# Group-loop reordering across Pool, ScalarE, VectorE and TensorE: dilated-branch rotation placement, GLA square staging through PSUM, softmax-weight order, mean-matmul wait

A Trainium2 kernel in raw Bass, reviewed for correctness before it was run.

## The reference

~~~python
import math
import jax, jax.numpy as jnp
from jax import lax
import numpy as np
D_MODEL = 1024
BATCH = 1
SEQ = 512
DEPTH = 2
ROPE_THETA = 10000.0
NORM_EPS = 1e-6
BRANCH_W = D_MODEL // 2
N_BRANCH = 3
GLA_HEADS = 4
GLA_DV = BRANCH_W // GLA_HEADS
GLA_DK = GLA_DV // 2
GLA_RANK = 16
GLA_TAU = 16.0
GLA_CHUNK = 64
GLA_QK_W = GLA_HEADS * GLA_DK
DIFF_HEADS = 4
DIFF_D = BRANCH_W // (2 * DIFF_HEADS)
DIFF_QK_W = DIFF_HEADS * 2 * DIFF_D
DIFF_QBLOCK = 128
DIL_HEADS = 8
DIL_HD = BRANCH_W // DIL_HEADS
DIL_W = DIL_HEADS * DIL_HD
DIL_PATTERNS = ((128, 1), (512, 4), (2048, 16))
DIL_QBLOCK = 64
IN_SPLITS = (
    GLA_QK_W, GLA_QK_W, BRANCH_W, BRANCH_W, GLA_RANK, GLA_RANK,
    DIFF_QK_W, DIFF_QK_W, BRANCH_W, BRANCH_W,
    DIL_W, DIL_W, BRANCH_W, BRANCH_W,
    N_BRANCH * D_MODEL,
)
IN_COLS = sum(IN_SPLITS)
kernel_name = "hybrid_gla_diff_dilated_encoder"
def rms_norm(x, g):
    xf = x.astype(jnp.float32)
    y = xf * lax.rsqrt(jnp.mean(xf * xf, axis=-1, keepdims=True) + NORM_EPS)
    return (y * g.astype(jnp.float32)).astype(x.dtype)
def rope_tables(seq, dim):
    inv = 1.0 / (ROPE_THETA ** (jnp.arange(0, dim, 2, dtype=jnp.float32) / dim))
    ang = jnp.arange(seq, dtype=jnp.float32)[:, None] * inv[None, :]
    return jnp.cos(ang), jnp.sin(ang)
def apply_rope(x, cos, sin):
    x1, x2 = jnp.split(x.astype(jnp.float32), 2, axis=-1)
    return jnp.concatenate([x1 * cos - x2 * sin, x2 * cos + x1 * sin], axis=-1).astype(x.dtype)
def split_points():
    pts, acc = [], 0
    for s in IN_SPLITS[:-1]:
        acc += s
        pts.append(acc)
    return pts
def gla_one_direction(q, k, v, log_a):
    B, H, S, DK = q.shape
    DV = v.shape[-1]
    C = GLA_CHUNK
    N = S // C
    q = q.reshape(B, H, N, C, DK)
    k = k.reshape(B, H, N, C, DK)
    v = v.reshape(B, H, N, C, DV)
    b = jnp.cumsum(log_a.reshape(B, H, N, C, DK), axis=3)
    b_last = b[:, :, :, -1:, :]
    q_hat = q * jnp.exp(b)
    k_hat = k * jnp.exp(-b)
    tri = jnp.tril(jnp.ones((C, C), dtype=bool))
    att = jnp.where(tri, jnp.einsum('bhncd,bhnjd->bhncj', q_hat, k_hat), 0.0)
    o_intra = jnp.einsum('bhncj,bhnje->bhnce', att, v)
    k_end = k * jnp.exp(b_last - b)
    upd = jnp.einsum('bhncd,bhnce->nbhde', k_end, v)
    decay = jnp.moveaxis(jnp.exp(b_last[:, :, :, 0, :]), 2, 0)[..., None]
    def step(state, inp):
        d, u = inp
        return d * state + u, state
    _, s_in = lax.scan(step, jnp.zeros((B, H, DK, DV), q.dtype), (decay, upd))
    o_inter = jnp.einsum('bhncd,nbhde->bhnce', q_hat, s_in)
    return (o_intra + o_inter).reshape(B, H, S, DV)
def diff_attention(q, k, v, lam):
    B, H, _, S, d = q.shape
    nb = S // DIFF_QBLOCK
    qb = jnp.moveaxis(q.reshape(B, H, 2, nb, DIFF_QBLOCK, d), 3, 0)
    scale = d ** -0.5
    def block(qblk):
        s = jnp.einsum('bhtqd,bhtkd->bhtqk', qblk, k, preferred_element_type=jnp.float32) * scale
        p = jax.nn.softmax(s, axis=-1)
        w = p[:, :, 0] - lam * p[:, :, 1]
        return jnp.einsum('bhqk,bhke->bhqe', w.astype(v.dtype), v)
    o = lax.map(block, qb)
    return jnp.moveaxis(o, 0, 2).reshape(B, H, S, 2 * d)
def dilated_window_attention(q, k, v, dilation, half):
    B, H, S, hd = q.shape
    Sr = S // dilation
    bq = math.gcd(DIL_QBLOCK, Sr)
    nb = Sr // bq
    L = bq + 2 * half
    def to_classes(t):
        return t.reshape(B, H, Sr, dilation, hd).transpose(0, 1, 3, 2, 4)
    qc, kc, vc = to_classes(q), to_classes(k), to_classes(v)
    pad = ((0, 0), (0, 0), (0, 0), (half, half), (0, 0))
    kp = jnp.pad(kc, pad)
    vp = jnp.pad(vc, pad)
    idx = (jnp.arange(nb) * bq)[:, None] + jnp.arange(L)[None, :]
    kb = kp[:, :, :, idx, :]
    vb = vp[:, :, :, idx, :]
    qb = qc.reshape(B, H, dilation, nb, bq, hd)
    s = jnp.einsum('bhrnqd,bhrnld->bhrnql', qb, kb, preferred_element_type=jnp.float32) * (hd ** -0.5)
    rel = jnp.arange(L)[None, :] - half - jnp.arange(bq)[:, None]
    src = idx[:, None, :] - half
    valid = (jnp.abs(rel) <= half)[None] & (src >= 0) & (src < Sr)
    s = jnp.where(valid, s, -1e30)
    lse = jax.nn.logsumexp(s, axis=-1)
    p = jnp.exp(s - lse[..., None])
    o = jnp.einsum('bhrnql,bhrnld->bhrnqd', p.astype(v.dtype), vb)
    o = o.reshape(B, H, dilation, Sr, hd).transpose(0, 1, 3, 2, 4).reshape(B, H, S, hd)
    lse = lse.reshape(B, H, dilation, Sr).transpose(0, 1, 3, 2).reshape(B, H, S)
    return o, lse
def hybrid_layer(x, layer, cos_b, sin_b, cos_c, sin_c, norm_g, w_in, gla_gate_up, gla_gate_b,
                 gla_norm_g, diff_lambda, diff_norm_g, w_branch, w_out):
    B, S, _ = x.shape
    f32 = jnp.float32
    h = rms_norm(x, norm_g)
    proj = jnp.einsum('bsd,dc->bsc', h, w_in)
    (a_q, a_k, a_v, a_g, a_lf, a_lb,
     b_q, b_k, b_v, b_g,
     c_q, c_k, c_v, c_g, merge) = jnp.split(proj, split_points(), axis=-1)
    def heads(t, n):
        return t.reshape(B, S, n, -1).transpose(0, 2, 1, 3)
    qa = heads(a_q, GLA_HEADS).astype(f32) * (GLA_DK ** -0.5)
    ka = heads(a_k, GLA_HEADS).astype(f32)
    va = heads(a_v, GLA_HEADS).astype(f32)
    la_f = heads(jax.nn.log_sigmoid((a_lf @ gla_gate_up[0] + gla_gate_b[0]).astype(f32)) / GLA_TAU, GLA_HEADS)
    la_b = heads(jax.nn.log_sigmoid((a_lb @ gla_gate_up[1] + gla_gate_b[1]).astype(f32)) / GLA_TAU, GLA_HEADS)
    flip = lambda t: jnp.flip(t, axis=2)
    o_a = gla_one_direction(qa, ka, va, la_f) + flip(gla_one_direction(flip(qa), flip(ka), flip(va), flip(la_b)))
    o_a = rms_norm(o_a.transpose(0, 2, 1, 3), gla_norm_g).reshape(B, S, BRANCH_W).astype(x.dtype)
    y_a = o_a * jax.nn.silu(a_g)
    qb = apply_rope(b_q.reshape(B, S, DIFF_HEADS, 2, DIFF_D).transpose(0, 2, 3, 1, 4), cos_b, sin_b)
    kb = apply_rope(b_k.reshape(B, S, DIFF_HEADS, 2, DIFF_D).transpose(0, 2, 3, 1, 4), cos_b, sin_b)
    vb = heads(b_v, DIFF_HEADS)
    lam_init = 0.8 - 0.6 * math.exp(-0.3 * layer)
    dl = diff_lambda.astype(f32)
    lam = jnp.exp(jnp.sum(dl[0] * dl[1])) - jnp.exp(jnp.sum(dl[2] * dl[3])) + lam_init
    o_b = diff_attention(qb, kb, vb, lam)
    o_b = rms_norm(o_b.transpose(0, 2, 1, 3), diff_norm_g) * (1.0 - lam_init)
    y_b = o_b.reshape(B, S, BRANCH_W).astype(x.dtype) * jax.nn.silu(b_g)
    qc = apply_rope(heads(c_q, DIL_HEADS), cos_c, sin_c)
    kc = apply_rope(heads(c_k, DIL_HEADS), cos_c, sin_c)
    vc = heads(c_v, DIL_HEADS)
    outs, lses = [], []
    for window, dil in DIL_PATTERNS:
        o_g, lse_g = dilated_window_attention(qc, kc, vc, dil, window // (2 * dil))
        outs.append(o_g)
        lses.append(lse_g)
    wts = jax.nn.softmax(jnp.stack(lses, axis=0), axis=0)
    o_c = jnp.einsum('gbhs,gbhsd->bhsd', wts, jnp.stack(outs, axis=0).astype(f32))
    y_c = o_c.transpose(0, 2, 1, 3).reshape(B, S, BRANCH_W).astype(x.dtype) * jax.nn.silu(c_g)
    y = jnp.stack([y_a, y_b, y_c], axis=2)
    z = jnp.einsum('bsgw,gwd->bsgd', y, w_branch)
    gates = jax.nn.sigmoid(merge.reshape(B, S, N_BRANCH, D_MODEL))
    mixed = jnp.sum(gates * z, axis=2)
    return x + jnp.einsum('bsd,de->bse', mixed, w_out)
def setup_inputs(seed: int = 0) -> dict:
    key = jax.random.key(seed)
    ks = jax.random.split(key, 12)
    nrm = jax.random.normal
    return {
        "x": nrm(ks[0], (BATCH, SEQ, D_MODEL), jnp.float32),
        "norm_g": 1.0 + 0.02 * nrm(ks[1], (DEPTH, D_MODEL), jnp.float32),
        "w_in": nrm(ks[2], (DEPTH, D_MODEL, IN_COLS), jnp.float32) * D_MODEL ** -0.5,
        "gla_gate_up": nrm(ks[3], (DEPTH, 2, GLA_RANK, GLA_QK_W), jnp.float32) * GLA_RANK ** -0.5,
        "gla_gate_b": 0.02 * nrm(ks[4], (DEPTH, 2, GLA_QK_W), jnp.float32),
        "gla_norm_g": 1.0 + 0.02 * nrm(ks[5], (DEPTH, GLA_DV), jnp.float32),
        "diff_lambda": 0.1 * nrm(ks[6], (DEPTH, 4, DIFF_D), jnp.float32),
        "diff_norm_g": 1.0 + 0.02 * nrm(ks[7], (DEPTH, 2 * DIFF_D), jnp.float32),
        "w_branch": nrm(ks[8], (DEPTH, N_BRANCH, BRANCH_W, D_MODEL), jnp.float32) * BRANCH_W ** -0.5,
        "w_out": nrm(ks[9], (DEPTH, D_MODEL, D_MODEL), jnp.float32) * D_MODEL ** -0.5,
        "final_norm_g": 1.0 + 0.02 * nrm(ks[10], (D_MODEL,), jnp.float32),
    }
def reference(x, norm_g, w_in, gla_gate_up, gla_gate_b, gla_norm_g, diff_lambda, diff_norm_g,
              w_branch, w_out, final_norm_g):
    S = x.shape[1]
    cos_b, sin_b = rope_tables(S, DIFF_D)
    cos_c, sin_c = rope_tables(S, DIL_HD)
    for layer in range(DEPTH):
        x = hybrid_layer(x, layer, cos_b, sin_b, cos_c, sin_c, norm_g[layer], w_in[layer],
                         gla_gate_up[layer], gla_gate_b[layer], gla_norm_g[layer],
                         diff_lambda[layer], diff_norm_g[layer], w_branch[layer], w_out[layer])
    return rms_norm(x, final_norm_g)
_drawn_inputs = setup_inputs
def setup_inputs(seed=0):
    import zlib
    import numpy as np
    out = dict(_drawn_inputs(seed))
    spreads = {}
    factors = {'gla_gate_b': 8.0, 'gla_norm_g': 6.054, 'diff_norm_g': 8.0, 'final_norm_g': 2.918}
    for name, (base, spread) in spreads.items():
        noise = np.random.default_rng([zlib.crc32(name.encode()), seed]).standard_normal(out[name].shape)
        drawn = base * np.exp(spread * noise) if base else spread * noise
        out[name] = __import__('jax').numpy.asarray(drawn.astype(out[name].dtype))
    for name, factor in factors.items():
        out[name] = (out[name] * factor).astype(out[name].dtype)
    return out
~~~

## The kernel before

This version passed the check below.

Parts that the change does not touch are left out, as marked.

~~~python
import math
from contextlib import ExitStack
import numpy as np
import concourse.bass as bass
from concourse import mybir
F32 = mybir.dt.float32
F32R = mybir.dt.float32r
U32 = mybir.dt.uint32
ACT = mybir.ActivationFunctionType
ALU = mybir.AluOpType
AX_X = mybir.AxisListType.X
P = 128
DEPTH, S, D = 2, 512, 1024
KT = D // P
QB = S // P
NG = 4
DK, DV = 64, 128
RANK = 16
CH = 64
NC = S // CH
HD = 64
THETA, EPS = 10000.0, 1e-6
PATTERNS = ((128, 1), (512, 4), (2048, 16))
TAU = 16.0
TILES = ["v0", "v1", "v2", "v3", "a", "bq", "bk", "cq", "ck", "ag", "bg", "cg", "m0", "m1", "m2", "m3", "m4", "m5"]
NT = len(TILES)
T = {name: n for n, name in enumerate(TILES)}
UNIT_TILES = TILES[4:]
GU = 3 + len(UNIT_TILES)
ROWS_LAYER = 1 + NG * GU + 12 + 8
BRANCH_ROW, OUT_ROW = 1 + NG * GU, 1 + NG * GU + 12
RAW = 3
LOADS_FIRST = [len([n for n in range(4) if (n + 1) % RAW == s]) for s in range(RAW)]
LOADS_GROUP = [len(range(s, GU, RAW)) for s in range(RAW)]
LOADS_LAYER = [LOADS_FIRST[s] + NG * LOADS_GROUP[s] + len([c for c in range(3, 20) if (c + 2) % RAW == s]) for s in range(RAW)]
assert sum(LOADS_LAYER) == ROWS_LAYER
SLOT = [1, 2, 0, 3, 0, 1, 2, 3, 0, 1, 2, 3, 0, 1, 2, 0, 3]
VALUES = ["bv", "cv", "av"]
assert len(SLOT) == GU and (GU - 3) % RAW == 2
SPLIT = 4
OUT_SLOT = [3, 1, 2, 0]
BRANCH_SLOTS = 3
LAYER_TILES = 1 + NG * NT + 24 + 8
BRANCH_TILE, OUT_TILE = 1 + NG * NT, 1 + NG * NT + 24
FILLERS = ["cg", "m0", "m1", "m2", "m3", "m4", "m5"]
BY_DVE = ["ag", "bg", "cg"]
BY_ACT = [n for n in TILES if n not in BY_DVE]
C_NG, C_GA, C_GD, C_DL, C_LI, NPAR = 0, 8, 9, 10, 266, 268
# ... lines 49 to 77 left out
def freed_by(u):
    return 4 if u < 3 else T[UNIT_TILES[u - 3]] + 1
def q_of(n, head):
    return 6 * n + head
# ... lines 82 to 87 left out
def build(nc, x_d, w_d, par_d, up_d, fin_d, cos_d, sin_d, lmask_d, cmask_d, gmask_d, ident_d, out_d, gate_d, xkeep_d):
    with ExitStack() as ctx:
        def sb(name, shape, dt=F32):
            return ctx.enter_context(nc.sbuf_tensor(name, shape, dt))
        def bank(name):
            return ctx.enter_context(nc.psum_tensor(name, [P, S], F32))
        def sig(name, per, credit=0):
            return Signal(ctx.enter_context(nc.semaphore(name)), per, credit)
# ... lines 96 to 107 left out
        up = sb("up", [P, P + 1])
        sc = sb("sc", [P, 8])
        with nc.sbuf_tensor("group", [P, 3 * NG, S], F32) as group:
            pass
        yl = sb("yl", [P, 3 * NG, S], F32R)
        v = group[:, 0:3, :].rearrange("p a s -> p (a s)").rearrange("p (b c) -> p b c", b=QB)
        sg = group[:, 3:6, :]
        cum = group[:, 6, :]
        rest = group[:, 7, :]
# ... lines 117 to 120 left out
        junk = rr[:, 1, 0:HD]
        sqa, sqb = rest, cum
        sq_high, sq_low = yl[:, 8, :], yl[:, 9, :]
        low = sb("low", [2 * RANK, S])
        total = sb("total", [P, NC])
# ... lines 126 to 149 left out
        turn = [bank("turn0"), bank("turn1")]
        obank, mbank = bank("obank"), bank("mbank")
        zbanks = score + turn + [obank, mbank]
        s_x = [sig(f"s_x{n}", 16) for n in range(4)]
        s_const = sig("s_const", 16 * 7)
# ... lines 155 to 183 left out
        wt_ready = sig("wt_ready", 12, 1)
        sq_done = sig("sq_done", 2)
        sq_high_done = sig("sq_high_done", 2)
        r_done = sig("r_done", 1)
        act_grp = sig("act_grp", 4)
# ... lines 189 to 201 left out
        w_ready = sig("w_ready", 12)
        y_read = sig("y_read", 3, 1)
        sq_low_done = sig("sq_low_done", 2)
        s_mean = sig("s_mean", 0)
        dve_grp = sig("dve_grp", 35)
# ... lines 207 to 227 left out
        def free_of(name, L, i):
            if name in BY_DVE:
                return dve_free.at(L, len(BY_DVE) * i + (BY_DVE.index(name) + 1))
            return act_free.at(L, len(BY_ACT) * i + (BY_ACT.index(name) + 1))
        def high_of_y(L, k):
            return yh_ab.at(L, k + 1) if k < 2 * NG else yh_c.at(L, k - 2 * NG + 1)
        def rows_of(head):
            return slice(HD * head, HD * head + HD)
        def low_parts(eng, t, n, head):
            own, other = rows_of(head), rows_of(1 - head)
            return eng.tensor_tensor(yh[other, q_of(n, head):low_of(n, head) + 1:4, :], t[own, 0:2, :],
                                     yh[own, q_of(n, head):high_of(n, head) + 1:2, :].bitcast(F32), ALU.subtract)
        def apart(eng):
            eng.sem_inc(s_passed.sem, 1)
        @block.sync
        def _(sp):
# ... lines 244 to 249 left out
            with sp.Fori(0, DEPTH) as L:
                sp.wait_ge(*y_read.at(L * NG, 0))
                sp.dma_start(par[:, :], par_d[L, :, :]).then_inc(s_par.sem, 16)
                for n in range(RAW + 1):
# ... lines 254 to 270 left out
                        sp.wait_ge(*tile_done.at(L, BRANCH_TILE + 1))
                        sp.wait_ge(*x_kept.at(L + 1, 0))
                        sp.dma_start(x[:, :, :], xkeep_d).then_inc(x_back.sem, 16)
            for k in range(KT):
                sp.wait_ge(*out_ready.at(0, k + 1))
                sp.dma_start(out_d[:, k, :], y[:, k, :]).then_inc(s_out.sem, 16)
            sp.wait_ge(*s_out.at(0, 16 * KT))
        @block.gpsimd
        def _(pool):
            pool.sem_inc(split_done.sem, RAW)
            def split(L, i, n, slot, free):
                s, per_group, count = arrival(n)
                src = raw_w[:, s, :, :]
                pool.wait_ge(*loaded[s].at(L, 16 * (i * per_group + count)))
                pool.wait_ge(*tile_done.at(L, free))
                apart(pool)
                pool.tensor_scalar(wh[:, slot, :, :], src, 1.0, 1.0, ALU.mult, ALU.mult).then_inc(pool_high.sem, 1)
                pool.wait_ge(*pool_high.at(L, i * GU + (n + 1)))
                apart(pool)
                for k in range(0, KT, KT // 2):
                    half = slice(k, k + KT // 2)
                    ins = pool.tensor_tensor(wl[:, slot, half, :], src[:, half, :], wh[:, slot, half, :].bitcast(F32), ALU.subtract)
                ins.then_inc(split_done.sem, 1)
            with pool.Fori(0, DEPTH) as L:
                for n in range(4):
                    split(L, 0, n, OUT_SLOT[n], OUT_TILE + 5 + n - LAYER_TILES)
                for k in range(1, KT, 2):
                    pool.wait_ge(*hh_ready.at(L, k + 1))
                    apart(pool)
                    pool.tensor_tensor(hl[:, k, :], six[:, k % 6, :], hh[:, k, :].bitcast(F32), ALU.subtract).then_inc(h_odd.sem, 1)
                def tiles(i):
                    G = L * NG + i
                    grp = Chain(pool, pool_grp, G)
                    for u in range(3, GU):
                        if u == 3 + UNIT_TILES.index("m0"):
                            pool.wait_ge(*swapped.at(G, 2 * 64))
                            apart(pool)
                            grp.did(pool.tensor_tensor(raw[:, :, :], raw[:, :, :], cos[:, :].unsqueeze(1).to_broadcast([P, 2, S]), ALU.mult))
                            grp.did(pool.tensor_tensor(rot[:, :, :], rot[:, :, :], sin[:, :].unsqueeze(1).to_broadcast([P, 2, S]), ALU.mult))
                            grp.last()
                            apart(pool)
                            pool.tensor_tensor(raw[:, :, :], raw[:, :, :], rot[:, :, :], ALU.add).then_inc(c_rotated.sem, 1)
                        if u == 3 + UNIT_TILES.index("m2"):
                            pool.wait_ge(*qk_high.at(G, 4))
                            pool.wait_ge(*split_done.at(L, i * GU + (u + 1)))
                            apart(pool)
                            grp.did(low_parts(pool, raw, 1, 0))
                            grp.last()
                            apart(pool)
                            low_parts(pool, raw, 1, 1).then_inc(c_parts.sem, 1)
                            pool.wait_ge(*c_parts.at(G, 1))
                        before = [t for t in range(u) if SLOT[t] == SLOT[u]]
                        split(L, i, 1 + u, SLOT[u], i * NT + (1 + (freed_by(before[-1]) if before else 0)))
                with pool.Fori(0, NG - 1) as i:
                    tiles(i)
                    for u in range(3):
                        last = max(t for t in range(GU) if SLOT[t] == SLOT[u])
                        split(L, i, 1 + GU + u, SLOT[u], i * NT + (1 + freed_by(last)))
                tiles(NG - 1)
                for c in range(12):
                    if c == BRANCH_SLOTS:
                        pool.wait_ge(*ab_normed.at((L + 1) * NG, 0))
                        apart(pool)
                        for k in range(2 * NG):
                            pool.tensor_scalar(yh[:, k, :], y[:, k, :], 1.0, 1.0, ALU.mult, ALU.mult).then_inc(yh_ab.sem, 1)
                    last = (NG - 1) * NT + 1 + freed_by(GU - 4 + c) if c < BRANCH_SLOTS else BRANCH_TILE + 2 * (c - BRANCH_SLOTS + 1)
                    split(L, 0, BRANCH_ROW + c, SLOT[c % BRANCH_SLOTS], last)
                for o in range(8):
                    last = BRANCH_TILE if o == 0 else BRANCH_TILE + 2 * (9 + o) if o < SPLIT else OUT_TILE + o - SPLIT + 1
                    split(L, 0, OUT_ROW + o, OUT_SLOT[o % SPLIT], last)
        @block.scalar
        def _(act):
# ... lines 343 to 348 left out
            def square_of_x(n, e):
                act.wait_ge(*x_ready.at(n - 1, e + 1))
                if e >= 6:
                    act.wait_ge(*xacc_done.at(n, e - 5))
                act.activation(six[:, sq_slot(e), :], x[:, e, :], ACT.Square).then_inc(xsq_done.sem, 1)
            def rsqrt_of_x(n):
                act.wait_ge(*xsum_done.at(n, 2))
                act.activation(rx, mbank[:, :], ACT.Ln, bias=cst[:, 0:1], scale=P / D).then_inc(act_pre.sem, 1)
                act.wait_ge(*act_pre.at(n, 1))
                act.activation(rx, rx, ACT.Exp, scale=-0.5).then_inc(xr_done.sem, 1)
# ... lines 359 to 364 left out
            with act.Fori(0, DEPTH) as L:
                rsqrt_of_x(L)
                act.wait_ge(*dve_pre.at(L, 2))
                act.activation(sc[:, 0:2], sc[:, 0:2], ACT.Exp).then_inc(lam_exp.sem, 1)
                for k in range(KT):
                    act.wait_ge(*t_ready.at(L, k + 1))
# ... lines 371 to 378 left out
                with act.Fori(0, NG) as i:
                    G = L * NG + i
# ... lines 381 to 448 left out
                    copy_low(0)
                    def tanh_gate(k, name):
                        have(name)
                        act.activation(sg[:, k, :], proj[T[name] % 2][:, :], ACT.Tanh, scale=0.5).then_inc(tanh_done.sem, 1)
                    def merge_gate(m):
                        have(f"m{m}")
                        act.wait_ge(*gstored[m % 2].at(G, 16 * (m // 2)))
                        free(act.activation(gstage[:, m % 2, :], proj[T[f"m{m}"] % 2][:, :], ACT.Tanh, scale=0.5))
                        act.wait_ge(*free_of(f"m{m}", L, i))
                        act.dma_start(gate_d[i * 6 + m, :, :], gstage[:, m % 2, :]).then_inc(gstored[m % 2].sem, 16)
                    def exp(j):
                        act.wait_ge(*max_ready.at(G, j + 1))
                        if j >= 4:
                            act.wait_ge(*w_ready.at(G, unit_of(j - 4) + 1))
                        src, k = (score[j % 2][:, :], 1.0) if j < 8 else (sneg[:, j % 2, :], -1.0)
                        act.activation(probs[:, j % 4, :], src, ACT.Exp, bias=negmax[:, j:j + 1], scale=k,
                                       accum_out=sums[:, j:j + 1]).then_inc(exp_done.sem, 1)
                    def turned(u):
                        act.wait_ge(*turn_done.at(G, u + 1))
                        if u == 4:
                            act.wait_ge(*out_done.at(G, 3))
                        q = (u if u < 4 else (u - 4) // 2) * P
                        act.activation((wt if u < 4 or u % 2 == 0 else wt1)[:, :, q:q + P], turn[u % 2][:, :].rearrange("p (k q) -> p k q", k=QB),
                                       ACT.Copy).then_inc(wt_ready.sem, 1)
                    tanh_gate(0, "ag")
                    tanh_gate(1, "bg")
                    exp(0)
                    exp(1)
                    for u in range(4):
                        exp(2 * u + 2)
                        exp(2 * u + 3)
                        if u == 0:
                            high_parts(1)
                            act.wait_ge(*out_done.at(G, 1))
                            act.activation(sqa[:, :], obank[:, :], ACT.Square).then_inc(sq_done.sem, 1)
                            act.activation(sq_high, obank[:, :], ACT.Square).then_inc(sq_high_done.sem, 1)
                        turned(u)
                        if u == 0:
                            copy_high(1)
                            tanh_gate(2, "cg")
                        if u == 1:
                            copy_low(1)
                        if u >= 2:
                            merge_gate(u - 2)
                    act.wait_ge(*out_done.at(G, 3))
                    act.activation(sqb[:, :], obank[:, :], ACT.Square).then_inc(sq_done.sem, 1)
                    act.wait_ge(*out_done.at(G, 2))
                    act.activation(sq_high, obank[:, :], ACT.Square).then_inc(sq_high_done.sem, 1)
                    for u in range(4, 10):
                        exp(u + 6)
                        turned(u)
                        if u == 5:
                            merge_gate(2)
                            act.wait_ge(*out_done.at(G, 2))
                            grp.did(act.activation(rr[:, 0, :], mbank[:, :], ACT.Ln, bias=cst[:, 0:1]))
                            act.wait_ge(*out_done.at(G, 4))
                            grp.did(act.activation(rr[:, 1, :], obank[:, :], ACT.Ln, bias=cst[:, 0:1]))
                            grp.last()
                            act.activation(rr[:, :, :], rr[:, :, :], ACT.Exp, scale=-0.5).then_inc(r_done.sem, 1)
                        if u == 7:
                            merge_gate(3)
                        if u == 9:
                            merge_gate(4)
                    turned(10)
                    turned(11)
                    merge_gate(5)
                    grp.close()
                act.wait_ge(*y_read.at((L + 1) * NG, 0))
                load_gates(0)
                load_gates(1)
# ... lines 519 to 529 left out
        def _(dve):
            dve.sem_inc(y_read.sem, 1)
            dve.sem_inc(z_read.sem, 6)
            dve.sem_inc(x_ready.sem, 8)
# ... lines 534 to 550 left out
            def normed(L, k, dst, g):
                return dve.scalar_tensor_tensor(dst, x[:, k, :], g[:, k:k + 1], rx, ALU.mult, ALU.mult)
            with dve.Fori(0, DEPTH) as L:
                chain = Chain(dve, dve_pre, L)
                dve.wait_ge(*s_par.at(L, 16))
                dl = par[:, C_DL:C_DL + 4 * HD].rearrange("p (n d) -> p n d", n=4)
                apart(dve)
                chain.did(dve.tensor_tensor_reduce(junk[:, :], dl[:, 0, :], dl[:, 1, :], 1.0, 0.0, ALU.mult, ALU.add, sc[:, 0:1]))
                chain.last()
                apart(dve)
                chain.did(dve.tensor_tensor_reduce(junk[:, :], dl[:, 2, :], dl[:, 3, :], 1.0, 0.0, ALU.mult, ALU.add, sc[:, 1:2]))
                dve.wait_ge(*xr_done.at(L, 1))
                def low_part(k):
                    dve.wait_ge(*hh_ready.at(L, k + 1))
                    dve.tensor_tensor(hl[:, k, :], six[:, k % 6, :], hh[:, k, :].bitcast(F32), ALU.subtract).then_inc(h_even.sem, 1)
                for k in range(KT):
                    if k >= 6:
# ... lines 568 to 572 left out
                dve.wait_ge(*lam_exp.at(L, 1))
                chain.did(dve.tensor_tensor(sc[:, 2:3], sc[:, 1:2], sc[:, 0:1], ALU.subtract))
                chain.last()
                chain.did(dve.tensor_tensor(sc[:, 2:3], sc[:, 2:3], par[:, C_LI:C_LI + 1], ALU.subtract))
                chain.did(dve.tensor_scalar(sc[:, 3:4], par[:, C_GA:C_GA + 1], 0.5, None, ALU.mult))
                chain.did(dve.tensor_scalar(sc[:, 4:5], par[:, C_GD:C_GD + 1], par[:, C_LI + 1:C_LI + 2], 0.5, ALU.mult, ALU.mult))
                chain.last()
                chain.close()
                apart(dve)
                with dve.Fori(0, NG) as i:
                    G = L * NG + i
# ... lines 584 to 591 left out
                    dve.wait_ge(*soft_ready.at(G, 1))
                    grp.did(dve.tensor_tensor(rest, rest, qhat, ALU.subtract))
                    grp.last()
                    f, b = slice(0, DK), slice(DK, P)
                    grp.did(dve.tensor_tensor_scan(cum[f, :], cmask[f, :], rest[f, :], 0.0, ALU.mult, ALU.add))
                    grp.did(dve.tensor_tensor_scan(cum[b, ::-1], cmask[b, ::-1], rest[b, ::-1], 0.0, ALU.mult, ALU.add))
                    grp.last()
                    cumc = cum.rearrange("p (n c) -> p n c", n=NC)
# ... lines 600 to 602 left out
                    dve.tensor_tensor(rest.rearrange("p (n c) -> p n c", n=NC),
                                      total[:, :].unsqueeze(2).to_broadcast([P, NC, CH]), cumc, ALU.subtract).then_inc(cum_ready.sem, 1)
                    dve.wait_ge(*free_of("a", L, i))
                    dve.wait_ge(*decay_done.at(G, 4))
                    for t, m in ((qhat, 0), (cum, 1), (rest, 1)):
                        ins = dve.tensor_tensor(t, raw[:, m, :], t, ALU.mult)
                    ins.then_inc(a_read.sem, 1)
                    dve.wait_ge(*swapped.at(G, 64))
                    grp.did(dve.tensor_tensor(raw_b[:, :, :], raw_b[:, :, :], cos[:, :].unsqueeze(1).to_broadcast([P, 2, S]), ALU.mult))
                    grp.did(dve.tensor_tensor(rot_b[:, :, :], rot_b[:, :, :], sin[:, :].unsqueeze(1).to_broadcast([P, 2, S]), ALU.mult))
                    grp.last()
                    dve.tensor_tensor(w[:, :, :], raw_b[:, :, :], rot_b[:, :, :], ALU.add).then_inc(b_rotated.sem, 1)
# ... lines 615 to 618 left out
                    def silu(k, name):
                        dve.wait_ge(*tanh_done.at(G, k + 1))
                        free(dve.scalar_tensor_tensor(sg[:, k, :], sg[:, k, :], 1.0, proj[T[name] % 2][:, :], ALU.add, ALU.mult))
                    silu(0, "ag")
                    dve.wait_ge(*glaatt_done.at(G, 1))
# ... lines 624 to 630 left out
                    dve.tensor_tensor(attsum[:, :], att[:, 0, :], att[:, 1, :], ALU.add).then_inc(att_ready.sem, 1)
                    def row_max(j):
                        dve.wait_ge(*score_done.at(G, j + 1))
                        if j < 8:
                            dve.tensor_reduce(negmax[:, j:j + 1], score[j % 2][:, :], AX_X, ALU.max, negate=True).then_inc(max_ready.sem, 1)
                        else:
# ... lines 637 to 640 left out
                            dve.tensor_tensor_reduce(sneg[:, j % 2, :], score[j % 2][:, :], lmask[:, S - P - P * b:2 * S - P - P * b], -1.0, 3.0e38,
                                                     ALU.add, ALU.min, negmax[:, j:j + 1]).then_inc(max_ready.sem, 1)
                    row_max(0)
                    row_max(1)
                    silu(1, "bg")
                    dve.wait_ge(*upd_done.at(G, 1))
                    f, b = slice(0, DK), slice(DK, P)
                    def update(n):
                        return (mbank if n % 2 else turn[1])[:, (n // 2) * DV:(n // 2 + 1) * DV]
                    for n in range(NC - 1):
                        r = NC - 1 - n
                        if n:
                            grp.last()
                        dve.scalar_tensor_tensor(state[f, n + 1, :], state[f, n, :], decay[f, n:n + 1], update(n)[f, :], ALU.mult, ALU.add)
                        ins = dve.scalar_tensor_tensor(state[b, r - 1, :], state[b, r, :], decay[b, r:r + 1], update(r)[b, :], ALU.mult, ALU.add)
                        if n < NC - 2:
                            grp.did(ins)
                    ins.then_inc(state_ready.sem, 1)
                    def weights(u):
                        if u >= 2:
                            dve.wait_ge(*turn_done.at(G, u - 1))
                        if u < 4:
                            a, c = 2 * u, 2 * u + 1
                            dve.wait_ge(*exp_done.at(G, c + 1))
                            grp.did(dve.reciprocal(rs[:, a:a + 2], sums[:, a:a + 2]))
                            grp.last()
                            grp.did(dve.tensor_scalar(rs[:, c:c + 1], rs[:, c:c + 1], sc[:, 2:3], None, ALU.mult))
                            grp.did(dve.tensor_scalar(w[:, u % 2, :], probs[:, a % 4, :], rs[:, a:a + 1], None, ALU.mult))
                            grp.last()
                            dve.scalar_tensor_tensor(w[:, u % 2, :], probs[:, c % 4, :], rs[:, c:c + 1], w[:, u % 2, :],
                                                     ALU.mult, ALU.add).then_inc(w_ready.sem, 1)
                        else:
                            j = u + 4
                            dve.wait_ge(*exp_done.at(G, j + 1))
                            grp.did(dve.reciprocal(rs[:, j:j + 1], sums[:, j:j + 1]))
                            grp.last()
                            dve.tensor_scalar(w[:, u % 2, :], probs[:, j % 4, :], rs[:, j:j + 1], None, ALU.mult).then_inc(w_ready.sem, 1)
                    dve.wait_ge(*b_parts.at(G, 1))
                    for u in range(4):
                        row_max(2 * u + 2)
                        row_max(2 * u + 3)
                        weights(u)
                        if u == 0:
                            dve.wait_ge(*sq_done.at(G, 1))
                            dve.wait_ge(*sq_high_done.at(G, 1))
                            dve.tensor_tensor(sq_low, sqa[:, :], sq_high.bitcast(F32), ALU.subtract).then_inc(sq_low_done.sem, 1)
                            dve.scalar_tensor_tensor(y[:, i, :], obank[:, :], sc[:, 3:4], sg[:, 0, :], ALU.mult, ALU.mult).then_inc(y_read.sem, 1)
                        if u == 1:
                            silu(2, "cg")
                    row_max(10)
                    weights(4)
                    dve.wait_ge(*sq_done.at(G, 2))
                    dve.wait_ge(*sq_high_done.at(G, 2))
                    dve.tensor_tensor(sq_low, sqb[:, :], sq_high.bitcast(F32), ALU.subtract).then_inc(sq_low_done.sem, 1)
                    dve.scalar_tensor_tensor(y[:, NG + i, :], obank[:, :], sc[:, 4:5], sg[:, 1, :], ALU.mult, ALU.mult).then_inc(y_read.sem, 1)
                    for u in range(5, 12):
                        if u < 10:
                            row_max(u + 6)
                        weights(u)
                        if u == 8:
                            dve.wait_ge(*r_done.at(G, 1))
                            dve.wait_ge(*y_read.at(G, 2))
                            grp.did(dve.tensor_tensor(y[:, i, :], y[:, i, :], rr[:, 0, :], ALU.mult))
                            dve.tensor_tensor(y[:, NG + i, :], y[:, NG + i, :], rr[:, 1, :], ALU.mult).then_inc(ab_normed.sem, 1)
                    dve.wait_ge(*out_done.at(G, 5))
                    dve.scalar_tensor_tensor(y[:, 2 * NG + i, :], mbank[:, :], 0.5, sg[:, 2, :], ALU.mult, ALU.mult).then_inc(y_read.sem, 1)
                    dve.wait_ge(*y_read.at(G, 3))
                    grp.close()
                for k in range(3 * NG):
                    dve.wait_ge(*high_of_y(L, k))
                    dve.tensor_tensor(yl[:, k, :], y[:, k, :], yh[:, k, :].bitcast(F32), ALU.subtract).then_inc(yl_ready.sem, 1)
                mix = Chain(dve, dve_mix, L)
                for d in range(KT):
                    dve.wait_ge(*gloaded[d % 2].at(L, 16 * (d // 2 + 1)))
                    for g in range(3):
                        zt = 3 * d + g
                        dve.wait_ge(*tile_done.at(L, BRANCH_TILE + zt + 1))
                        if g == 0 and d:
                            dve.wait_ge(*mixed.at(L, d))
                        dst = za[:, 0, :] if g == 0 else za[:, 1, :]
                        if g == 2:
                            mix.last()
                        dve.scalar_tensor_tensor(dst, gates[:, d % 2, g, :], 1.0, zbanks[zt % 6][:, :], ALU.add, ALU.mult).then_inc(z_read.sem, 1)
                        if g == 1:
                            dve.wait_ge(*z_read.at(L, zt + 1))
                            mix.did(dve.tensor_tensor(za[:, 0, :], za[:, 0, :], za[:, 1, :], ALU.add))
                    dve.wait_ge(*z_read.at(L, 3 * d + 3))
                    mix.did(dve.tensor_tensor(hh[:, d, :], za[:, 0, :], za[:, 1, :], ALU.add))
                    mix.did(dve.tensor_tensor(za[:, 0, :], za[:, 0, :], za[:, 1, :], ALU.add))
                    mix.last()
                    dve.tensor_tensor(hl[:, d, :], za[:, 0, :], hh[:, d, :].bitcast(F32), ALU.subtract).then_inc(mixed.sem, 1)
                mix.close()
                dve.wait_ge(*x_back.at(L, 16))
                for e in range(KT):
                    dve.wait_ge(*tile_done.at(L, OUT_TILE + e + 1))
                    dve.scalar_tensor_tensor(x[:, e, :], proj[e % 2][:, :], 0.5, x[:, e, :], ALU.mult, ALU.add).then_inc(x_ready.sem, 1)
                    if e >= 2:
                        add_square(L + 1, e - 1)
# ... lines 739 to 744 left out
        def _(pe):
            pe.sem_inc(tile_done.sem, LAYER_TILES)
            pe.wait_ge(*s_mean.at(0, 1))
            def x_mean(n):
                pe.wait_ge(*xacc_done.at(n, KT - 2))
                pe.matmul(mbank[:, :], mean[:, :].bitcast(F32), six[:, sq_slot(0), :], start=True, stop=False).then_inc(xsum_done.sem, 1)
                pe.wait_ge(*xsq_done.at(n, KT))
                pe.matmul(mbank[:, :], mean[:, :].bitcast(F32), six[:, sq_slot(KT - 1), :], start=False, stop=True).then_inc(xsum_done.sem, 1)
            def product(dst, slot, ks):
                for k in ks:
# ... lines 755 to 759 left out
            with pe.Fori(0, DEPTH) as L:
# ... lines 761 to 772 left out
                with pe.Fori(0, NG) as i:
                    G = L * NG + i
# ... lines 775 to 781 left out
                    def project(name, ks=range(KT)):
                        t, u = T[name], 3 + UNIT_TILES.index(name)
                        if 0 in ks:
                            arrived(u)
# ... lines 786 to 823 left out
                    for n in range(NC):
                        r = slice(CH * (n % 2), CH * (n % 2) + CH)
                        dst = (mbank if n % 2 else turn[1])[:, (n // 2) * DV:(n // 2 + 1) * DV]
                        last = pe.matmul(dst, kend[r, n // 2, :], v[r, n // 2, 0:DV], start=(n < 2), stop=(n >= NC - 2), skip_group_check=True)
                    last.then_inc(upd_done.sem, 1)
                    project("bg")
                    def scores(p):
                        if p == 0:
                            pe.wait_ge(*copied[0].at(G, 64))
                            pe.wait_ge(*att_ready.at(G, 1))
                        elif p < 5:
                            pe.wait_ge(*exp_done.at(G, 2 * p))
                        else:
                            pe.wait_ge(*max_ready.at(G, 2 * p))
                        if p == 4:
                            pe.wait_ge(*copied[1].at(G, 64))
                        n, b = p // 4, p % 4
                        q = slice(P * b, P * b + P)
                        for head in range(2):
                            pe.matmul(score[head][:, :], yh[:, q_of(n, head), q], yh[:, high_of(n, head), :], start=True, stop=False)
                            pe.matmul(score[head][:, :], yh[:, q_of(n, head), q], yh[:, low_of(n, head), :], start=False, stop=True).then_inc(score_done.sem, 1)
                    def turn_weights(u):
                        pe.wait_ge(*w_ready.at(G, u + 1))
                        if u >= 2:
                            pe.wait_ge(*wt_ready.at(G, u - 1))
                        for k in range(QB):
                            last = pe.transpose(turn[u % 2][:, P * k:P * k + P], w[:, u % 2, P * k:P * k + P], ident[:, :])
                        last.then_inc(turn_done.sem, 1)
                    def values(ready, done, *products):
                        pe.wait_ge(*wt_ready.at(G, ready))
                        for k in range(QB):
                            for dst, cols, weights in products:
                                last = pe.matmul(dst, v[:, k, cols], weights[:, k, :], start=(k == 0), stop=(k == QB - 1))
                        last.then_inc(done.sem, 1)
                    def mean_of(dst, n):
                        pe.wait_ge(*sq_high_done.at(G, n))
                        pe.matmul(dst[:, :], mean[:, :], sq_high, start=True, stop=False)
                        pe.wait_ge(*sq_low_done.at(G, n))
                        pe.matmul(dst[:, :], mean[:, :], sq_low, start=False, stop=True).then_inc(out_done.sem, 1)
                    scores(0)
                    fill(4)
                    scores(1)
                    fill(5)
                    pe.wait_ge(*state_ready.at(G, 1))
                    for b in range(QB):
                        t = slice(P * b, P * b + P)
                        pe.matmul(obank[:, t], v[:, b, 0:DV], attsum[:, t], start=(b == 0), stop=False, skip_group_check=True)
                        for n in (2 * b, 2 * b + 1):
                            t = slice(CH * n, CH * n + CH)
                            last = pe.matmul(obank[:, t], state[:, n, :], qhat[:, t], start=False, stop=(n == NC - 1), skip_group_check=True)
                    last.then_inc(out_done.sem, 1)
                    turn_weights(0)
                    for u in range(1, 4):
                        scores(u + 1)
                        fill(5)
                        if u == 1:
                            mean_of(mbank, 1)
                        turn_weights(u)
                    fill(3)
                    values(4, out_done, (obank[:, :], slice(P, 2 * P), wt))
                    for u in range(4, 10):
                        if u % 2 == 0:
                            scores(u // 2 + 3)
                        fill(3 if u in (5, 7) else 4)
                        turn_weights(u)
                        if u == 5:
                            pe.wait_ge(*y_read.at(G, 2))
                            mean_of(obank, 2)
                    fill(4)
                    turn_weights(10)
                    turn_weights(11)
                    fill(3)
                    assert filled == KT * len(FILLERS)
                    pe.wait_ge(*r_done.at(G, 1))
                    values(12, out_done, (mbank[0:HD, :], slice(2 * P, 2 * P + HD), wt),
                           (mbank[HD:P, :], slice(2 * P + HD, 3 * P), wt1))
                with pe.Fori(0, 2) as half:
                    for c in range(6):
# ... lines 902 to 956 left out
def stream(w_in, w_branch, w_out):
# ... lines 958 to 960 left out
    for i in range(NG):
        for name in VALUES:
            order.append(np.arange(P) + at[name] + P * i)
        for name in UNIT_TILES:
            if name == "a":
                order.append(np.concatenate([np.arange(DK) + at[t] + DK * i for t in ("aq", "ak")]))
# ... lines 967 to 1000 left out
def kernel(x, norm_g, w_in, gla_gate_up, gla_gate_b, gla_norm_g, diff_lambda, diff_norm_g, w_branch, w_out, final_norm_g):
# ... lines 1002 to 1007 left out
    arrays = {
        "x_t": np.ascontiguousarray(x.reshape(S, KT, P).transpose(2, 1, 0)),
        "weights": stream(w_in, w_branch, w_out),
        "params": parameters(norm_g, gla_norm_g, diff_lambda, diff_norm_g),
        "decay_w": decay_projections(gla_gate_up, gla_gate_b),
# ... lines 1013 to 1016 left out
    args = [nc.dram_tensor(n, a.shape, mybir.dt.from_np(a.dtype), kind="ExternalInput").ap() for n, a in arrays.items()]
    out = nc.dram_tensor("out_t", (P, KT, S), F32, kind="ExternalOutput").ap()
    gate_scratch = nc.dram_tensor("gate_scratch", (3 * KT, P, S), F32, kind="Internal").ap()
    x_scratch = nc.dram_tensor("x_scratch", (P, KT, S), F32, kind="Internal").ap()
# ... lines 1021 to 1024 left out
~~~

## The change

The change shortens waits inside each group iteration. Pool splits the `m0` weights before it rotates the dilated-branch q/k, so TensorE's filler projections get their weights sooner. ScalarE puts the GLA square in the idle PSUM bank `mbank` instead of SBUF. VectorE issues each unit's softmax weights before the next row maxima, and the mean matmul keeps one wait that already implies the other.

~~~diff
--- before.py
+++ after.py
@@ -301,9 +301,9 @@
                 def tiles(i):
                     G = L * NG + i
                     grp = Chain(pool, pool_grp, G)
                     for u in range(3, GU):
-                        if u == 3 + UNIT_TILES.index("m0"):
+                        if u == 3 + UNIT_TILES.index("m1"):
                             pool.wait_ge(*swapped.at(G, 2 * 64))
                             apart(pool)
                             grp.did(pool.tensor_tensor(raw[:, :, :], raw[:, :, :], cos[:, :].unsqueeze(1).to_broadcast([P, 2, S]), ALU.mult))
                             grp.did(pool.tensor_tensor(rot[:, :, :], rot[:, :, :], sin[:, :].unsqueeze(1).to_broadcast([P, 2, S]), ALU.mult))
@@ -479,9 +479,9 @@
                         exp(2 * u + 3)
                         if u == 0:
                             high_parts(1)
                             act.wait_ge(*out_done.at(G, 1))
-                            act.activation(sqa[:, :], obank[:, :], ACT.Square).then_inc(sq_done.sem, 1)
+                            act.activation(mbank[:, :], obank[:, :], ACT.Square).then_inc(sq_done.sem, 1)
                             act.activation(sq_high, obank[:, :], ACT.Square).then_inc(sq_high_done.sem, 1)
                         turned(u)
                         if u == 0:
                             copy_high(1)
@@ -675,29 +675,32 @@
                             grp.did(dve.reciprocal(rs[:, j:j + 1], sums[:, j:j + 1]))
                             grp.last()
                             dve.tensor_scalar(w[:, u % 2, :], probs[:, j % 4, :], rs[:, j:j + 1], None, ALU.mult).then_inc(w_ready.sem, 1)
                     dve.wait_ge(*b_parts.at(G, 1))
-                    for u in range(4):
+                    row_max(2)
+                    row_max(3)
+                    weights(0)
+                    for u in range(1, 4):
+                        weights(u)
+                        if u == 1:
+                            dve.wait_ge(*sq_done.at(G, 1))
+                            dve.wait_ge(*sq_high_done.at(G, 1))
+                            dve.tensor_tensor(sq_low, mbank[:, :], sq_high.bitcast(F32), ALU.subtract).then_inc(sq_low_done.sem, 1)
+                            dve.scalar_tensor_tensor(y[:, i, :], obank[:, :], sc[:, 3:4], sg[:, 0, :], ALU.mult, ALU.mult).then_inc(y_read.sem, 1)
                         row_max(2 * u + 2)
                         row_max(2 * u + 3)
-                        weights(u)
-                        if u == 0:
-                            dve.wait_ge(*sq_done.at(G, 1))
-                            dve.wait_ge(*sq_high_done.at(G, 1))
-                            dve.tensor_tensor(sq_low, sqa[:, :], sq_high.bitcast(F32), ALU.subtract).then_inc(sq_low_done.sem, 1)
-                            dve.scalar_tensor_tensor(y[:, i, :], obank[:, :], sc[:, 3:4], sg[:, 0, :], ALU.mult, ALU.mult).then_inc(y_read.sem, 1)
                         if u == 1:
                             silu(2, "cg")
+                    weights(4)
                     row_max(10)
-                    weights(4)
                     dve.wait_ge(*sq_done.at(G, 2))
                     dve.wait_ge(*sq_high_done.at(G, 2))
                     dve.tensor_tensor(sq_low, sqb[:, :], sq_high.bitcast(F32), ALU.subtract).then_inc(sq_low_done.sem, 1)
                     dve.scalar_tensor_tensor(y[:, NG + i, :], obank[:, :], sc[:, 4:5], sg[:, 1, :], ALU.mult, ALU.mult).then_inc(y_read.sem, 1)
                     for u in range(5, 12):
+                        weights(u)
                         if u < 10:
                             row_max(u + 6)
-                        weights(u)
                         if u == 8:
                             dve.wait_ge(*r_done.at(G, 1))
                             dve.wait_ge(*y_read.at(G, 2))
                             grp.did(dve.tensor_tensor(y[:, i, :], y[:, i, :], rr[:, 0, :], ALU.mult))
@@ -855,11 +858,10 @@
                             for dst, cols, weights in products:
                                 last = pe.matmul(dst, v[:, k, cols], weights[:, k, :], start=(k == 0), stop=(k == QB - 1))
                         last.then_inc(done.sem, 1)
                     def mean_of(dst, n):
-                        pe.wait_ge(*sq_high_done.at(G, n))
+                        pe.wait_ge(*sq_low_done.at(G, n))
                         pe.matmul(dst[:, :], mean[:, :], sq_high, start=True, stop=False)
-                        pe.wait_ge(*sq_low_done.at(G, n))
                         pe.matmul(dst[:, :], mean[:, :], sq_low, start=False, stop=True).then_inc(out_done.sem, 1)
                     scores(0)
                     fill(4)
                     scores(1)
~~~

## The check

The check is the build for the chip, then a run in the instruction-level simulator with its race detector on. The run must end, and the outputs must be finite and agree with the reference within bounds. The ways it can end:

A. it passes
B. a data race: two accesses to the same memory (SBUF, PSUM or DRAM) that nothing orders, a PSUM bank conflict among them
C. a semaphore race: a wait that different increments can meet, or an increment or clear that is not ordered with a wait and can change what the wait sees
D. deadlock or hang: instructions wait on each other for ever, whether the build finds the cycle, the simulator stops, or the run times out
E. NaN or inf turns up in an output or on the way
F. wrong values: finite, but they differ from the reference by more than the check allows
G. a read of memory that was never written or still holds another tile's data, or an access out of bounds
H. the build refuses the kernel: no space, an operand or instruction that the hardware rules do not allow, or a check of the builder such as low-precision accumulation
I. the chip stops the program with an error

## The review, before the run

**`mbank` as staging (new use).** TensorE fills it with the odd GLA updates, and VectorE reads them in the state recurrence, ending with `state_ready`. TensorE waits for `state_ready`, writes `obank` and raises `out_done` to 1. ScalarE waits `out_done.at(G, 1)` before `act.activation(mbank[:, :], obank[:, :], ACT.Square)`, so the last VectorE read of `mbank` precedes the overwrite.

VectorE waits for both `sq_done` and `sq_high_done` before reading `mbank`. TensorE next writes `mbank` in `mean_of(mbank, 1)`, after `sq_low_done`, which is raised by that same VectorE read. Between these points TensorE touches only `turn[0]`, `score` and `proj`, so no bank collision appears.

The mean matmul uses `start=True` over the full bank, so bits left from the update group do not matter. Later, `Ln` waits for `out_done` 2 and `values(12, ...)` waits for `r_done`, as before.

**Operand rules.** ScalarE writes fp32 to PSUM, which is legal. The `sq_low` subtraction has one PSUM input and one SBUF input, within the PSUM page of the Trainium skill's limit of one PSUM tensor input for VectorE.

**Dropped `sq_high_done` wait in `mean_of`.** For n=1 and n=2, VectorE waits for `sq_high_done.at(G, n)` before the instruction that increments `sq_low_done`. The `sq_high` write therefore reaches TensorE transitively. The second `sq_high` write follows `out_done` 3, after the first mean has read it.

**`obank` reuse.** `values(4, ...)` overwrites `obank`. VectorE's read into `y[:, i, :]` now sits after `weights(1)` but before `weights(2)` and `weights(3)`. TensorE has consumed `w_ready` 4 by then, so the read is still ordered.

**VectorE order, units 0 to 3.**
- `weights(1)` needs `exp_done` 4, so row maxima 2 and 3, which are already issued.
- `row_max(4)` needs `scores(2)`, which needs `exp_done` 4 and sits before TensorE's `mean_of` wait.
- `weights(2)` needs exps 4 and 5 and `turn_done` 1; `weights(3)` needs exps 6 and 7 and `turn_done` 2. Their maxima come one trip earlier.
- `silu(2, "cg")` still follows `row_max(5)`. TensorE needs that bank for `m1` only after `scores(3)`.

**Units 4 to 11.**
- `weights(u)` needs exp(u+4). The maxima issued by then run through u+5, or through 15 at u = 11.
- `row_max(10)` needs `scores(5)`, which needs `max_ready` 10. Maxima 8 and 9 precede it.
- For u=6, `row_max(12)` needs `scores(6)`, which needs `max_ready` 12, supplied by `row_max(11)`. The same pattern holds through 15.
- `exp(j)` waits for `w_ready` of unit `unit_of(j - 4)`. That weight is always issued earlier, for example exp(12) needs `w_ready` 5.

**Buffers under this order.** `w[:, u % 2, :]` keeps its `turn_done.at(G, u - 1)` wait, and `weights(1)` follows the `b_parts` wait. The `rs` columns are disjoint. `sneg` reuse is guarded in lines not shown. The old order ran `row_max(10)` before `weights(4)`, so it already needed its own exp wait, and the new order only strengthens that.

**Pool move.** The `m0` split is u=11 in slot 3. Its previous tenant is u=7 (`ck`), so it waits only for the `ck` projection and the load. The `ck` projection already precedes the second swap. Rotation then runs before u=12. ScalarE's `high_parts(1)` must consume the rotated data, and Pool's `qk_high` wait stays at u=13, so there is no cycle. TensorE first needs `m1` at filler step 16, after `scores(3)`. The later readers of `raw` keep their explicit `c_rotated`/`qk_high`/`c_parts` chain.

**Counts.** `sq_done`, `sq_high_done` and `sq_low_done` remain 2 per group, `max_ready` 16, `w_ready` 12 and `y_read` 3. The chain increments are the same calls. Filler steps still total 56.

**Numerics.** The same fp32 squares and the same high/low split are used; only the place of one square changes.

**Least trust.** The `mbank` hand-over among TensorE, ScalarE and VectorE deserves the least, because it relies on the race detector following transitive order. The hidden parts of `high_parts(1)` and the swap DMAs come next.

Chances: A 87%, B 5%, C 1%, D 4%, E 0.5%, F 1%, G 0.5%, H 0.5%, I 0.5%.

Forecast: A.

## The result

The version passed the check. It also gave the right result on a Trainium2 chip.

## An earlier try

An earlier version of this change failed with a data race:

~~~text
PsumBankConflict: PSUM bank conflict (core 0): PE WRITE(mbank) and the earlier DVE READ(mbank) both use PSUM bank 7, partitions 0-31, and nothing orders them: the earlier instruction is DVE instruction #79 and engine PE is only synchronized with DVE instructions through #74. Two engines may not access one 2048-byte PSUM bank within the same 32-partition quadrant at the same time, reads included and whether or not their bytes overlap (here partitions 0-127 on DVE and 0-127 on PE): the bank is one single-ported RAM per partition and the hardware does not arbitrate. On trn2 the NEFF runs to completion and NRT reports TRAINIUM_NC_ERROR_TYPE_PSUM_COLLISION (NRT_EXEC_COMPLETED_WITH_ERR, code 1004), a colliding read can return corrupted data and a colliding Activation or DVE write is mostly dropped; measured for every pairing of a PE write, an Activation read or write and a DVE read or write in one block, clean across quadrants and across banks. Order the two with a semaphore wait, or put them on different banks. (neuron-cc's scheduler fences such pairs, in a pass concourse does not run; Tile serializes the accesses to each PSUM bank.)
[cut]
~~~

From that version to this one:

~~~diff
--- before.py
+++ after.py
@@ -853,21 +853,20 @@
                             last = pe.transpose(turn[u % 2][:, P * k:P * k + P], w[:, u % 2, P * k:P * k + P], ident[:, :])
                         last.then_inc(turn_done.sem, 1)
                     def values(ready, done, *products):
                         pe.wait_ge(*wt_ready.at(G, ready))
                         for k in range(QB):
                             for dst, cols, weights in products:
                                 last = pe.matmul(dst, v[:, k, cols], weights[:, k, :], start=(k == 0), stop=(k == QB - 1))
                         last.then_inc(done.sem, 1)
                     def mean_of(dst, n):
-                        pe.wait_ge(*sq_high_done.at(G, n))
+                        pe.wait_ge(*sq_low_done.at(G, n))
                         pe.matmul(dst[:, :], mean[:, :], sq_high, start=True, stop=False)
-                        pe.wait_ge(*sq_low_done.at(G, n))
                         pe.matmul(dst[:, :], mean[:, :], sq_low, start=False, stop=True).then_inc(out_done.sem, 1)
                     scores(0)
                     fill(4)
                     scores(1)
                     fill(5)
                     pe.wait_ge(*state_ready.at(G, 1))
                     for b in range(QB):
                         t = slice(P * b, P * b + P)
                         pe.matmul(obank[:, t], v[:, b, 0:DV], attsum[:, t], start=(b == 0), stop=False, skip_group_check=True)
~~~

## Which parts matter

Each of these was run through the same check:

- the change without its part at lines 483 to 483 (from `act.activation(sqa[:, :], obank[:, :], ACT.Square).then_inc(sq_done.se`) of the kernel before: produced NaN or inf ("NonfiniteError: dt.float32@mbank_set:[[512, 128], [1, 512]]_acted has 32640 nan elements, 49.8046875%")
- the change without its part at lines 679 to 691 (from `for u in range(4):`) of the kernel before: produced NaN or inf ("NonfiniteError: dt.float32@mbank_set:[[512, 128], [1, 512]]_acted has 30848 nan elements, 47.0703125%")
- the change without its part at lines 859 to 861 (from `pe.wait_ge(*sq_high_done.at(G, n))`) of the kernel before: failed with a data race ("PsumBankConflict: PSUM bank conflict (core 0): PE WRITE(mbank) and the earlier DVE READ(mbank) both use PSUM bank 7, partitions 0-31, and nothing orders them: the earlier instruction is DVE instruction #79 and engine PE is only synchronized with DVE instructions through #74. Two engines may not access one 2048-byte PSUM bank within the same 32-partition quadrant at the same time, reads included and whether or not their bytes overlap (here partitions 0-127 on DVE and 0-127 on PE): the bank is one single-ported RAM per partition and the hardware does not a")

## Why

The riskiest place is `mbank`, which now carries the GLA square from ScalarE to VectorE before TensorE puts the mean in it.

**ScalarE's write after the old contents.** VectorE reads the odd updates from `mbank` in the state recurrence, whose last instruction raises `state_ready`. TensorE waits `pe.wait_ge(*state_ready.at(G, 1))`, fills `obank`, and raises `out_done` to 1. ScalarE waits `act.wait_ge(*out_done.at(G, 1))` before it writes the square.

**VectorE's read after ScalarE's write.** VectorE waits `sq_done` 1 and `sq_high_done` 1 before `dve.tensor_tensor(sq_low, mbank[:, :], ...)`. That instruction has one PSUM input.

**TensorE's overwrite after VectorE's read.** The new first line of `mean_of`, `pe.wait_ge(*sq_low_done.at(G, n))`, orders it, since the subtraction itself raises `sq_low_done`. The earlier try and the run without this part decide the point: both report `PE WRITE(mbank)` against the earlier `DVE READ(mbank)`. With the old wait, `sq_high_done` put TensorE after ScalarE's write, because the square into `mbank` precedes `sq_high` on ScalarE. It did not put TensorE after VectorE's read. The old late wait covered only the second matmul, while the first one, with `start=True`, already writes the bank. While the square lay in SBUF that was harmless.

**The dropped wait.** TensorE still reads `sq_high`, written by ScalarE. VectorE waits `sq_high_done.at(G, n)` before raising `sq_low_done`, for n of 1 and 2, so the order is transitive. The passing run accepts it.

**Writer and reader must move together.** With ScalarE still writing `sqa`, VectorE would subtract from stale update sums in `mbank`. With VectorE still reading `sqa`, which is `rest`, it would subtract from the product last written there. Both runs ended in NaN: 32640 elements, which is 255 × 128, and 30848, which is 241 × 128. Whole columns of 128 partitions fit a broadcast mean gone negative under `ACT.Ln`. This reading is an inference, since the fill of `mean` is in lines left out and the message does not name the activation.

**The row maxima.** Each `weights(u)` needs maxima that the code issues before it, as in the old order.
- `weights(1)` needs `exp_done` 4, hence maxima 2 and 3, issued before the loop.
- `weights(3)` needs `exp_done` 8, hence maxima 6 and 7 from u = 2.
- `weights(4)` needs `exp_done` 9, hence maximum 8 from u = 3.
- `row_max(12)` at u = 6 needs `scores(6)`, which waits `max_ready` 12. Maximum 11 at u = 5 supplies it.

Asking for one more exponential in `weights(1)` to `weights(3)` could close a cycle, since its maximum is issued after those weights (not run).

**Pool.** Unit `m0` is u = 11 in slot 3, whose previous tenant is `ck` at u = 7. Besides its load, the split waits for the `ck` projection, which the second swap, awaited by the rotation, appears to need as well; the swap itself is in lines left out. TensorE reaches `m1` at filler step 16, after `scores(3)`.

**Not settled.** No run removes the Pool move, or the reorder of units 5 to 11, alone. The run without the first VectorE part also restored the old order of units 0 to 4, but its NaN fits the `sqa` mismatch and says nothing of that order. The passing version shows that all of it works together, not what each reorder gains.

## On a chip

A simulator pass with ordered accesses leaves open the chip's own timing and PSUM state; here the version also gave the right result on a Trainium2 chip. The PSUM page of the Trainium skill says that the hardware does not arbitrate a bank conflict and that colliding reads can return wrong data, so the `sq_low_done` wait matters there as well. How often the chip was run and the speed gained are not shown.

## The review in hindsight

The review was right. The deciding step was: "TensorE next writes `mbank` in `mean_of(mbank, 1)`, after `sq_low_done`, which is raised by that same VectorE read." That names the edge whose absence made the earlier try race, and it placed the least trust on the same hand-over.

One gap is real. Under "Dropped `sq_high_done` wait in `mean_of`" it argued only that losing the wait is safe, and the paragraph under The change called the kept wait one "that already implies the other". The review named the order after `sq_low_done`, but it did not say that the edit moves this wait ahead of the first matmul and that the `mbank` staging requires the move. The old text shows it: `start=True` into `dst` came before `sq_low_done` was waited for. A reader could take the edit for a tidy-up and revert it, which the run without that part shows to be a data race.

The counts for units, slots and filler steps agree with the printed lines.

## What to carry to other kernels

When an intermediate moves from SBUF into a PSUM bank that a later matmul overwrites, check that the matmul's first write waits for the last reader of the intermediate, not only for its writer. A wait between the first and second matmul of an accumulation does not hold back the first one's write. Move the writer and the reader of a staging buffer together: each half left behind here produced NaN rather than a race. Before replacing two waits by one, check that the engine that raises the kept semaphore waits for the dropped one, at the matching count, before the instruction that raises it, and that the kept wait stands ahead of every access that either wait guarded.
